# A change to a kernel

A Trainium2 kernel in raw Bass. Each change is traced through the code before it is run; then its result is given, and at the end why.

## The inputs

From the reference program:

~~~python
D_MODEL = 1024
BATCH = 1
SEQ = 512
DEPTH = 2
N_A_LAYERS = DEPTH // 2
N_B_LAYERS = DEPTH - N_A_LAYERS
D_FF = 2816
RMS_EPS = 1e-6
RWKV_HEAD_DIM = 64
RWKV_HEADS = D_MODEL // RWKV_HEAD_DIM
D_DECAY_LORA = 64
D_AAA_LORA = 64
D_MV_LORA = 32
D_GATE_LORA = 64
GN_EPS = 64e-5
DIL_GROUPS = ((128, 1), (512, 4), (2048, 16))
N_GROUPS = len(DIL_GROUPS)
ATTN_HEAD_DIM = 64
ATTN_HEADS = D_MODEL // ATTN_HEAD_DIM
Q_WIDTH = N_GROUPS * ATTN_HEADS * ATTN_HEAD_DIM
NEG_INF = -1e30
kernel_name = "rwkv7_yoco_dilated_macaron"
_drawn_inputs = setup_inputs
def setup_inputs(seed: int = 0) -> dict:
    key = jax.random.key(seed)
    ks = iter(jax.random.split(key, 40))
    f32 = jnp.float32
    D, F, NA, NB = D_MODEL, D_FF, N_A_LAYERS, N_B_LAYERS
    H, N = RWKV_HEADS, RWKV_HEAD_DIM
    def nrm(shape, scale):
        return jax.random.normal(next(ks), shape, f32) * scale
    def gain(shape):
        return 1.0 + nrm(shape, 0.02)
    def unif(shape, lo, hi):
        return jax.random.uniform(next(ks), shape, f32, lo, hi)
    return {
        "x": nrm((BATCH, SEQ, D), 1.0),
        "ffn_norm": gain((DEPTH, 2, D)),
        "ffn_w_in": nrm((DEPTH, 2, D, 2 * F), D ** -0.5),
        "ffn_w_out": nrm((DEPTH, 2, F, D), F ** -0.5),
        "mix_norm": gain((DEPTH, D)),
        "rwkv_mu": unif((NA, 6, D), 0.0, 1.0),
        "rwkv_w_rkv": nrm((NA, 3, D, D), D ** -0.5),
        "rwkv_w0": unif((NA, D), -5.0, -1.0),
        "rwkv_w1": nrm((NA, D, D_DECAY_LORA), D ** -0.5),
        "rwkv_w2": nrm((NA, D_DECAY_LORA, D), 0.1 * D_DECAY_LORA ** -0.5),
        "rwkv_a0": nrm((NA, D), 0.1),
        "rwkv_a1": nrm((NA, D, D_AAA_LORA), D ** -0.5),
        "rwkv_a2": nrm((NA, D_AAA_LORA, D), 0.5 * D_AAA_LORA ** -0.5),
        "rwkv_v0": 1.0 + nrm((NA - 1, D), 0.1),
        "rwkv_v1": nrm((NA - 1, D, D_MV_LORA), D ** -0.5),
        "rwkv_v2": nrm((NA - 1, D_MV_LORA, D), 0.5 * D_MV_LORA ** -0.5),
        "rwkv_g1": nrm((NA, D, D_GATE_LORA), D ** -0.5),
        "rwkv_g2": nrm((NA, D_GATE_LORA, D), D_GATE_LORA ** -0.5),
        "rwkv_k_k": 0.85 + nrm((NA, D), 0.05),
        "rwkv_k_a": 1.0 + nrm((NA, D), 0.05),
        "rwkv_r_k": nrm((NA, H, N), 0.1),
        "rwkv_ln_w": gain((NA, D)),
        "rwkv_ln_b": nrm((NA, D), 0.02),
        "rwkv_w_o": nrm((NA, D, D), D ** -0.5),
        "kv_norm": gain((D,)),
        "w_kv": nrm((D, 2 * Q_WIDTH), D ** -0.5),
        "k_norm": gain((N_GROUPS, ATTN_HEAD_DIM)),
        "attn_w_q": nrm((NB, D, Q_WIDTH), D ** -0.5),
        "q_norm": gain((NB, N_GROUPS, ATTN_HEAD_DIM)),
        "attn_w_o": nrm((NB, ATTN_HEADS * ATTN_HEAD_DIM, D), (ATTN_HEADS * ATTN_HEAD_DIM) ** -0.5),
    }
def setup_inputs(seed=0):
    import zlib
    import numpy as np
    out = dict(_drawn_inputs(seed))
    spreads = {}
    factors = {'ffn_norm': 3.323,
     'mix_norm': 2.884,
     'rwkv_w1': 8.0,
     'rwkv_w2': 8.0,
     'rwkv_k_k': 3.06,
     'rwkv_ln_w': 5.329,
     'rwkv_ln_b': 5.223,
     'kv_norm': 8.0,
     'k_norm': 8.0,
     'q_norm': 8.0}
    for name, (base, spread) in spreads.items():
        noise = np.random.default_rng([zlib.crc32(name.encode()), seed]).standard_normal(out[name].shape)
        drawn = base * np.exp(spread * noise) if base else spread * noise
        out[name] = __import__('jax').numpy.asarray(drawn.astype(out[name].dtype))
    for name, factor in factors.items():
        out[name] = (out[name] * factor).astype(out[name].dtype)
    return out
~~~

## The kernel

This version passes the check below. Parts that the changes do not touch are left out, as marked.

~~~python
from contextlib import ExitStack
import numpy as np
import concourse.bass as bass
from concourse import mybir
F32 = mybir.dt.float32
F32R = mybir.dt.float32r
ALU = mybir.AluOpType
ACT = mybir.ActivationFunctionType
AX = mybir.AxisListType
BF16 = mybir.dt.bfloat16
NEG = -1e30
P = 128
SLOTS = 4
LEAD = SLOTS - 1
# ... lines 15 to 33 left out
def rwkv_steps(pairs, chunks):
    order = []
    for entry in ORDER.split():
        place, n = entry.split(".")
        at = max(place.find("+"), place.find("-"))
# ... lines 39 to 56 left out
def build(nc, a, out, lo=0, upto=99):
    x_in = a["x"]
    _, T, D = x_in.shape
    KT = D // P
    FF = a["ffn_w_out"].shape[2]
    FT = FF // P
# ... lines 63 to 69 left out
    with ctx:
# ... lines 71 to 84 left out
        x, w_hi, ident, ones, par, stat, umask, lmask, ident2, head_ind = tensors(
# ... lines 86 to 88 left out
        (w_raw,) = tensors(ctx, w_raw=((SLOTS, CHUNK), F32))
# ... lines 90 to 93 left out
        (w_lo,) = tensors(ctx, w_lo=((SLOTS, CHUNK), F32R))
# ... lines 95 to 99 left out
        with ExitStack() as c:
# ... lines 101 to 111 left out
            wt_lo, wt_hi, gate, up, part = tensors(
                c, wt_lo=((SLOTS, 3, 2, P), F32R), wt_hi=((SLOTS, 3, 2, P), F32R), gate=((2, T), F32), up=((2, T), F32),
# ... lines 114 to 116 left out
        with ExitStack() as c:
            with ExitStack() as c1:
                lora_wa, lora_g, _, h, mixed, mix_hi, mix_lo, k_sq = tensors(
                    c1, lora_wa=((2, KT, P), F32), lora_g=((KT, P), F32), c1_gap=((32,), F32), h=((KT, T + 1), F32), mixed=((4, T), F32),
# ... lines 121 to 223 left out
        w_lo_ready = sem("w_lo_ready")
# ... lines 225 to 243 left out
        wt_step, wt_ready, wt_lo_ready, sums_step, normed_hi_ready, normed_lo_ready, product_done, snapshot = [sem(n) for n in (
            "wt_step", "wt_ready", "wt_lo_ready", "sums_step", "normed_hi_ready", "normed_lo_ready", "product_done", "snapshot")]
# ... lines 246 to 261 left out
             "attn_const", "negmax_ready", "scores_done", "p_ready", "pv_done", "converted", "merged",
             "exps_ready", "w_spread", "weighted", "o_hi_ready", "o_lo_ready", "spread_source", "picked_done")]
        u_copied = [sem(f"u_copied{f}") for f in range(2)]
        turn_done = [sem(f"turn_done{i}") for i in range(2)]
# ... lines 266 to 275 stand in the diff
            return [(src[:, h * 512:(h + 1) * 512], lambda slot, h=h: slot[:, h * 512:(h + 1) * 512])
                    for h in range(2)]
        def column_halves(srcs):
            return [(src, lambda slot, h=h: slot.rearrange("p (kt n) -> p kt n", kt=2)[:, :, h * 256:(h + 1) * 256])
                    for h, src in enumerate(srcs)]
        def split_hi(act, c, i=None, step=0):
            s = c % SLOTS
            for h in range(2):
                act.wait_ge(w_landed[s][h], plus((c // SLOTS + 1) * 16, i, step * 16 // SLOTS))
            if i is not None or c >= SLOTS:
                act.wait_ge(w_used, plus(c - SLOTS + 1, i, step))
            act.activation(w_hi[:, s, :], w_raw[:, s, :], ACT.Copy).then_inc(w_hi_ready, 1)
        def split_lo(pool, c, i=None, step=0):
            s = c % SLOTS
            pool.wait_ge(w_hi_ready, plus(c + 1, i, step))
            pool.tensor_tensor(w_lo[:, s, :], w_raw[:, s, :], w_hi[:, s, :].bitcast(F32),
                               ALU.subtract).then_inc(w_lo_ready, 1)
        def split_hi_run(act, c, n):
            if n >= 2 * SLOTS:
                with act.Fori(0, n // SLOTS) as i:
# ... lines 296 to 300 left out
        def split_lo_run(pool, c, n):
            if n >= 2 * SLOTS:
                with pool.Fori(0, n // SLOTS) as i:
                    for u in range(SLOTS):
                        split_lo(pool, c + u, i, SLOTS)
                c, n = c + n // SLOTS * SLOTS, n % SLOTS
            for u in range(n):
                split_lo(pool, c + u)
        def products(pe, o, s, w0, x_hi, x_lo, start, stop):
            hi, lo = w_hi[:, s, w0:w0 + P], w_lo[:, s, w0:w0 + P]
# ... lines 311 to 313 left out
        def products_turned(pe, o, s, w0, x_hi, x_lo, start, stop):
            hi, lo = w_hi[:, s, w0:w0 + 512], w_lo[:, s, w0:w0 + 512]
# ... lines 316 to 320 left out
        def update_dve(dve, ph):
# ... lines 322 to 338 left out
            def low(i):
                m = ph["order"][i]
                dve.wait_ge(xg_hi_ready, KT * p + i + 1)
                dve.scalar_tensor_tensor(xg_lo[:, m], x[:, m], col(ph["gain"], m), xg_hi[:, m].bitcast(F32),
                                         ALU.mult, ALU.subtract).then_inc(xg_lo_ready, 1)
# ... lines 344 to 371 left out
        def update_act(act, ph, first=0, end=KT):
            u, p, st = ph["x"], ph["prep"], ph["stat"]
            for i in range(first, end):
# ... lines 375 to 384 left out
                if u == 0 and i % 2 == 1 and i < 2 * LEAD - 2:
# ... lines 386 to 388 left out
        def mean_square_pe(pe, ph, b):
# ... lines 390 to 392 left out
            ts = slice(b * P, (b + 1) * P) if b < TB else slice(b - TB, T, TB)
# ... lines 394 to 437 left out
        PLAIN = 2
        TILES = FT - 2 * PLAIN
        WT_CHUNKS = 2 * TILES
        AHEAD = 6
        NORMED_STEPS = KT + 4
        C11, C21, C12, P5 = range(4)
        P1_DONE, P5_DONE, P6_DONE, P2_DONE, P7_DONE = range(1, 6)
        first, second = slice(0, HT), slice(HT, T)
        def seven_bank(n, m):
            return bank[4 * (n % 2) + m][:, 0:HT]
        def hid_at(f):
            return f - AHEAD if f >= AHEAD else f + FT - AHEAD
        def seven_start(ph):
            return ph["c0"] + PLAIN * G_CHUNKS
        def out_start(ph):
            return seven_start(ph) + WT_CHUNKS
        def ffn_load(sp, ph):
            n, c0 = ph["n"], ph["c0"]
            w_in = a["ffn_w_in"][n // 2, n % 2].rearrange("(kt p) (h n) -> p kt h n", p=P, h=2)
            w_out = a["ffn_w_out"][n // 2, n % 2]
            def group(g, js=range(G_CHUNKS)):
                for j in js:
                    load_chunk(sp, c0 + g * G_CHUNKS + j, column_halves([
                        w_in[:, 2 * j:2 * j + 2, h, g * 256:(g + 1) * 256] for h in range(2)]))
# ... lines 462 to 465 left out
            if ph["update"] is None:
                for gi in range(len(KV_GROUPS) - 2, len(KV_GROUPS)):
                    store_group(sp, plan[KV_PHASE - lo], gi)
# ... lines 469 to 481 stand in the diff
                for u in range(SLOTS):
                    load_chunk(sp, c1 + SLOTS + u, row_halves(
                        w_out[bass.ds(i * (SLOTS * P) + (SLOTS + AHEAD + u) * P, P), :]), i, SLOTS)
            for k in range(4 * SLOTS, FT):
                f = (k + AHEAD) % FT
                load_chunk(sp, c1 + k, row_halves(w_out[f * P:(f + 1) * P, :]))
        def weight_blocks(s):
            raw = w_raw[:, s, :].rearrange("p (a b g n) -> p a b g n", a=2, b=2, g=2)
            return raw[:, :, 0, 0, :], raw[:, :, 0, 1, :], raw[:, :, 1, 0, :], raw[:, :, 1, 1, :]
        def weight_sums(dve, ph, q, i=None):
            c, at = seven_start(ph) + q, ph["nth"] * WT_CHUNKS + q
            s = c % SLOTS
            for h in range(2):
                dve.wait_ge(w_landed[s][h], plus((c // SLOTS + 1) * 16, i, 16))
            dve.wait_ge(w_used, plus(c - SLOTS + 1, i, SLOTS))
            b11, b12, b21, b22 = weight_blocks(s)
            t1, t2, t4 = (wt[:, s, n] for n in range(3))
            dve.tensor_tensor(t1, b12, b11, ALU.subtract).then_inc(wt_step, 1)
            dve.wait_ge(wt_step, plus(2 * at + 1, i, 2 * SLOTS))
            dve.tensor_tensor(t2, b22, t1, ALU.subtract).then_inc(wt_step, 1)
            dve.tensor_tensor(b12, b22, b12, ALU.subtract)
            dve.wait_ge(wt_step, plus(2 * at + 2, i, 2 * SLOTS))
            dve.tensor_tensor(t4, b21, t2, ALU.subtract).then_inc(wt_ready, 1)
        def weight_sums_lo(dve, ph, q, i=None):
# ... lines 506 to 512 stand in the diff
            act.wait_ge(wt_ready, plus(at + 1, i, SLOTS))
            act.wait_ge(w_used, plus(c - SLOTS + 1, i, SLOTS))
            act.activation(wt_hi[:, s], wt[:, s], ACT.Copy)
            act.activation(w_hi[:, s, :], w_raw[:, s, :], ACT.Copy).then_inc(w_hi_ready, 1)
        def normed_dve(dve, ph):
# ... lines 518 to 522 left out
            at = NORMED_STEPS * ph["nth"] + KT
            dve.wait_ge(sums_step, at)
            dve.tensor_tensor(s1, a21, a22, ALU.add).then_inc(sums_step, 1)
            dve.tensor_tensor(a21, a11, a21, ALU.subtract).then_inc(sums_step, 1)
            dve.wait_ge(sums_step, at + 1)
            dve.tensor_tensor(s2, s1, a11, ALU.subtract).then_inc(sums_step, 1)
            dve.wait_ge(sums_step, at + 3)
            dve.tensor_tensor(s4, a12, s2, ALU.subtract).then_inc(sums_step, 1)
        def normed_halves(t):
            return [t[:, 2 * h:2 * h + 2, e] for e in (1, 0) for h in range(2)]
        def normed_his(act, ph, part_of):
            places = list(zip(normed_halves(xa_hi), normed_halves(xa))) + [(xs_hi[:, n], xs[:, n]) for n in range(3)]
            act.wait_ge(sums_step, NORMED_STEPS * ph["nth"] + NORMED_STEPS)
            for dst, src in places[part_of]:
                act.activation(dst, src, ACT.Copy).then_inc(normed_hi_ready, 1)
        def normed_lo_dve(dve, ph):
            for n, (dst, src, hi) in enumerate(zip(normed_halves(xa_lo), normed_halves(xa), normed_halves(xa_hi))):
                dve.wait_ge(normed_hi_ready, 7 * ph["nth"] + n + 1)
                dve.tensor_tensor(dst, src, hi.bitcast(F32), ALU.subtract).then_inc(normed_lo_ready, 1)
        def normed_lo_pool(pool, ph):
            pool.wait_ge(sums_step, NORMED_STEPS * ph["nth"] + NORMED_STEPS)
            for n in range(3):
                pool.wait_ge(normed_hi_ready, 7 * ph["nth"] + 5 + n)
                pool.tensor_tensor(xs_lo[:, n], xs[:, n], xs_hi[:, n].bitcast(F32), ALU.subtract).then_inc(normed_lo_ready, 1)
        def hid_slot(k):
            return (hid_first[:, 0, k], hid_first[:, 1, k]) if k < 2 else (hid_hl[:, 0, (k - 2) % SLOTS], hid_hl[:, 1, (k - 2) % SLOTS])
        def hid_source(k, i=None):
            return hid[:, k] if i is None else hid[:, bass.ds(plus(k, i, SLOTS), 1), :].rearrange("p a t -> p (a t)")
        def hid_high(act, ph, k, i=None):
            base, c1 = ph["nth"] * FT, out_start(ph)
            act.wait_ge(hid_done, base + min(k + AHEAD + 1, FT) if k < AHEAD else base + FT)
            if k >= 2:
                act.wait_ge(w_used, plus(c1 + max(k - SLOTS + 1, 0) if k >= AHEAD else c1, i, SLOTS))
            act.activation(hid_slot(k)[0], hid_source(k, i), ACT.Copy).then_inc(hid_hi_ready, 1)
        def hid_low(dve, ph, k, i=None):
            base = ph["nth"] * FT
            hi, low = hid_slot(k)
            dve.wait_ge(hid_hi_ready, plus(base + k + 1, i, SLOTS))
            dve.tensor_tensor(low, hid_source(k, i), hi.bitcast(F32), ALU.subtract).then_inc(hid_lo_ready, 1)
        def ffn_act(act, ph):
            c0, base = ph["c0"], ph["nth"] * FT
            cs, c1 = seven_start(ph), out_start(ph)
            def silu(t):
                act.wait_ge(gate_scaled, 2 * PLAIN * ph["nth"] + t + 1)
                act.activation(gate[:, t % 2], gate[:, t % 2], ACT.Silu).then_inc(silu_done, 1)
            def his(q, i=None):
                if q < WT_CHUNKS:
                    weight_his(act, ph, q, i)
                else:
                    split_hi(act, c1 + q - WT_CHUNKS)
            def copy(n, product, dst, src, i=None):
                act.wait_ge(product_done, plus(5 * (ph["nth"] * TILES + n) + product, i, 10))
                act.activation(dst, src, ACT.Copy).then_inc(snapshot, 1)
            def second_silu(n, i=None):
                act.wait_ge(w_used, plus(cs + 2 * n + 2, i, SLOTS))
                act.activation(gate[:, n % 2, second], seven_bank(n, C21), ACT.Silu).then_inc(silu_done, 1)
            def frame(n, i=None):
                his(2 * n + 2, i)
                copy(n, P1_DONE, seven_bank(n, C21), seven_bank(n, C11), i)
                if n == 0:
                    for t in range(2 * PLAIN - 2, 2 * PLAIN):
# ... lines 584 to 590 left out
                if n == 0:
                    act.wait_ge(hid_done, base + 2 * PLAIN - 1)
# ... lines 593 to 598 left out
            normed_his(act, ph, slice(0, 4))
# ... lines 600 to 602 left out
            normed_his(act, ph, slice(4, 7))
# ... lines 604 to 610 left out
            for n in range(TILES - 2, TILES):
# ... lines 612 to 614 left out
            split_hi(act, c1 + 2)
            second_silu(TILES - 1)
            split_hi(act, c1 + 3)
            hid_high(act, ph, 2)
            hid_high(act, ph, 3)
            for j in range(SLOTS, AHEAD):
                split_hi(act, c1 + j)
                hid_high(act, ph, j)
            with act.Fori(0, 3) as i:
                for u in range(SLOTS):
                    split_hi(act, c1 + AHEAD + u, i, SLOTS)
                    hid_high(act, ph, AHEAD + u, i)
            for j in range(AHEAD + 3 * SLOTS, FT + LEAD):
                if c1 + j < CHUNKS:
                    split_hi(act, c1 + j)
                if j < FT:
                    hid_high(act, ph, j)
        def ffn_dve(dve, ph):
            c0, base = ph["c0"], ph["nth"] * FT
            cs = seven_start(ph)
            def times(t, f, dst, i=None):
                dve.wait_ge(silu_done, plus(base + t + 1, i, 2))
                dve.wait_ge(up_scaled, plus(base + t + 1, i, 2))
# ... lines 638 to 647 left out
            def ups(n, i=None):
                f = n % 2
                dve.wait_ge(snapshot, plus(4 * (ph["nth"] * TILES + n + 1), i, 8))
                dve.wait_ge(w_used, plus(cs + 2 * n + 2, i, SLOTS))
                dve.tensor_tensor(up[:, f, first], seven_bank(n, C12), part[:, f, 0], ALU.add)
                dve.tensor_tensor(up[:, f, second], seven_bank(n, P5), part[:, f, 1], ALU.add).then_inc(up_scaled, 1)
            def seven_times(n, i=None):
                t = 2 * PLAIN + n
                if i is None:
                    times(t, n % 2, hid[:, hid_at(t)])
                else:
                    times(t, n % 2, hid[:, bass.ds(plus(t - AHEAD, i, 2), 1), :].rearrange("p a t -> p (a t)"), i)
            def frame(n, i=None):
                if n < TILES - 1:
                    weight_sums(dve, ph, 2 * n + 3, i)
                if n == 0:
                    plain_scaled(PLAIN - 1)
                elif n > 0:
                    ups(n - 1, i)
                if n < TILES - 1:
                    weight_sums_lo(dve, ph, 2 * n + 2, i)
                if n == 0:
                    plain_times(PLAIN - 1)
                elif n > 0:
                    seven_times(n - 1, i)
                if n < TILES - 1:
                    weight_sums_lo(dve, ph, 2 * n + 3, i)
                if n < TILES - 2:
# ... lines 676 to 687 left out
            with dve.Fori(0, TILES // 2 - 3) as i:
                for u in range(2):
                    frame(4 + u, i)
            for n in range(TILES - 2, TILES):
# ... lines 692 to 694 left out
            ups(TILES - 1)
            seven_times(TILES - 1)
            for k in range(2, AHEAD):
                hid_low(dve, ph, k)
            with dve.Fori(0, 3) as i:
                for u in range(SLOTS):
                    hid_low(dve, ph, AHEAD + u, i)
            for k in range(AHEAD + 3 * SLOTS, FT):
                hid_low(dve, ph, k)
        def ffn_pool(pool, ph):
# ... lines 705 to 712 stand in the diff
            if ph["update"] is None:
                pe.wait_ge(v_even, 2 * (KEYS_GROUPS - 1))
                pe.wait_ge(v_odd, 2 * (KEYS_GROUPS - 1))
# ... lines 716 to 722 stand in the diff
                        k = 2 * j + kk
                        if first:
                            pe.wait_ge(xg_lo_ready, KT * ph["prep"] + place(ph, k) + 1)
# ... lines 726 to 735 left out
            def product(n, q, o, weight, tokens, js=(0, 1), start=False):
                for j in js:
                    c = cs + 2 * n + j
# ... lines 739 to 746 left out
            def own(at):
                return lambda s, e: (w_hi[:, s, e * 512 + at * P:e * 512 + (at + 1) * P],
                                     w_lo[:, s, e * 512 + at * P:e * 512 + (at + 1) * P])
            def summed(w):
                return lambda s, e: (wt_hi[:, s, w, e], wt_lo[:, s, w, e])
# ... lines 752 to 755 left out
            b11, t3, b21, b22 = (own(at) for at in range(4))
            t1, t2, t4 = (summed(w) for w in range(3))
            a11, a12, s3, a22 = normed(0, first), normed(1, first), normed(0, second), normed(1, second)
            s1, s2, s4 = (token_sums(w) for w in range(3))
            def seven(n, i=None):
                def read(count):
# ... lines 762 to 773 stand in the diff
                product(n, q, c11, b21, a12).then_inc(product_done, 1)
                read(2)
                product(n, q, c21, t3, s3).then_inc(product_done, 1)
                product(n, q, c12, b22, s4, js=(0,))
# ... lines 778 to 786 left out
            for n in range(2):
                seven(n)
            with pe.Fori(0, TILES // 2 - 1) as i:
                for u in range(2):
# ... lines 791 to 797 stand in the diff
                    if start and m % 4 == 0:
                        pe.wait_ge(hid_done, base + FT - (0 if m >= 4 else 1))
                    last = products(pe, bank[m][:, :], c % SLOTS, m * P, hi, low, start, stop)
                    if stop and m < KT - 1:
# ... lines 802 to 805 left out
            with pe.Fori(0, 3) as i:
                for u in range(SLOTS):
                    rows(AHEAD + u, i=i)
            for k in range(AHEAD + 3 * SLOTS, FT):
                rows(k, stop=k == FT - 1)
# ... lines 811 to 891 left out
        def mix_lo_dve(dve, n):
            s = n % RING
            dve.wait_ge(mix_hi_ready, n + 1)
            dve.tensor_tensor(mix_lo[:, s], mixed[:, s], mix_hi[:, s].bitcast(F32),
                              ALU.subtract).then_inc(mix_lo_ready, 1)
# ... lines 897 to 899 left out
        def scale_lora_dve(dve):
# ... lines 901 to 910 left out
            for (_, own), (_, shifted) in zip(lora_places(1), lora_places(0)):
                dve.tensor_tensor(own, own, shifted, ALU.subtract).then_inc(rwkv_const, 1)
        def before_rwkv_dve(dve, ph):
# ... lines 914 to 924 left out
            dve.wait_ge(w_used, ph["c0"] - FT)
# ... lines 926 to 929 left out
        def rwkv_load(sp, ph):
# ... lines 931 to 933 left out
            sp.wait_ge(w_used, c0 - FT)
# ... lines 935 to 1001 left out
        def value_halves(m, odd):
# ... lines 1003 to 1005 left out
            for hh in range(2):
                dst = slice((1 - hh) * CH, (2 - hh) * CH)
# ... lines 1008 to 1049 left out
        def rwkv_project_dve(dve, ph):
# ... lines 1051 to 1070 left out
            for n in range(RING, MIX_TILES):
                mix_dve(dve, n)
                mix_lo_dve(dve, n)
                if n == 2 * KT + LEAD:
# ... lines 1075 to 1085 left out
        def rwkv_project_pe(pe, ph):
# ... lines 1087 to 1096 left out
                        mean_square_pe(pe, ph, b)
                if k == 4:
                    spread_pe(pe, ph)
# ... lines 1100 to 1106 stand in the diff
                        if m < 3:
                            pe.wait_ge(lora_scaled, (1, 3, 2)[m])
                    elif k == 0:
                        pe.wait_ge(projection_copied, 8 * (i - 1) + m + 1)
                    if i < 2:
                        last = products(pe, bank[m][:, :], s, m * P, mix_hi[:, slot], mix_lo[:, slot], k == 0, k == KT - 1)
                    else:
                        last = products_turned(pe, bank[m][:, :], s, m % 2 * 512,
                                               mix_hi[:, slot, m // 2 * P:m // 2 * P + P],
                                               mix_lo[:, slot, m // 2 * P:m // 2 * P + P], k == 0, k == KT - 1)
# ... lines 1117 to 1170 left out
        def work_free(pe, q, w):
            b, before = work_place[q, w]
            if before > 0:
                after_read(pe, *work_order[taken[b][before - 1]])
        def work_full(eng, q, *names):
            if q >= 0:
                eng.wait_ge(work_done, max(work_at[q, w] for w in names) + 1)
        def read_work(ins, q, w):
            ins.then_inc(work_read[read_at[q, w][0]], 1)
        def after_read(eng, q, w):
            if q >= 0:
                engine, n = read_at[q, w]
                eng.wait_ge(work_read[engine], n)
        def need(eng, name, q, n=None):
            per = EVENTS[name]
            if q >= 0 and per * q + (per if n is None else n) > 0:
                eng.wait_ge(S[name], per * q + (per if n is None else n))
        def done(ins, name):
            ins.then_inc(S[name], 1)
        def head(hh):
            return slice(hh * CH, (hh + 1) * CH)
# ... lines 1192 to 1206 left out
        def values_copied(eng, m):
            eng.wait_ge(v_even_copied, 2 * (m + 1))
            eng.wait_ge(v_odd_copied, 2 * (m + 1))
# ... lines 1210 to 1644 left out
        def ylo_pool(pool, q, _):
            need(pool, "y_hi", q)
            done(pool.tensor_tensor(y_lo[:, q], ys[:, :], y_hi[:, q].bitcast(F32), ALU.subtract), "y_lo")
        def ylast_dve(dve, q, _):
            need(dve, "y_hi", q)
            done(dve.tensor_tensor(y_lo[:, q], ys[:, :], y_hi[:, q].bitcast(F32), ALU.subtract), "y_lo")
# ... lines 1651 to 1699 left out
        def rwkv_act(act, ph):
# ... lines 1701 to 1706 left out
            split_hi_run(act, ph["c0"] + 3 * KT + SLOTS, min(KT - 1, CHUNKS - ph["c0"] - 3 * KT - SLOTS))
# ... lines 1708 to 1714 left out
        def rwkv_pool(pool, ph):
            pool_masks(pool)
            split_lo_run(pool, ph["c0"] + LEAD, KT)
            pool.memset(inorms_padded, 0.0).then_inc(sel_ready, 1)
            split_lo_run(pool, ph["c0"] + KT + LEAD, KT)
            pool_select(pool, ph)
            split_lo(pool, ph["c0"] + 2 * KT + LEAD)
            pool.wait_ge(projection_copied, 8 + 1)
            for step in (kp_pool, bkb_pool, bkk_pool, rk_pool):
                step(pool, 0, 0)
            split_lo_run(pool, ph["c0"] + 2 * KT + RING, KT - RING)
            for kind, q, n in steps:
                if kind == "wolo":
                    need(pool, "y", q - 1)
                    need(pool, "join", q)
                    split_lo(pool, ph["c0"] + 3 * KT + n)
# ... lines 1731 to 1733 left out
            split_lo_run(pool, ph["c0"] + 3 * KT + 2, min(KT + LEAD - 2, CHUNKS - ph["c0"] - 3 * KT - 2))
        def rwkv_pe(pe, ph):
            rwkv_project_pe(pe, ph)
            values_copied(pe, 2)
            c0 = ph["c0"] + 3 * KT
# ... lines 1739 to 1745 stand in the diff
                        need(pe, "yt", PAIRS_H - 1)
                    if k == 0 and m == 2:
                        after_read(pe, *work_order[taken[2][-1]])
# ... lines 1749 to 1766 left out
        COLS = 512
# ... lines 1768 to 1780 left out
        def qkv_source(kind, g, hf, j):
            w, first = (a["attn_w_q"][0], 0) if kind == "q" else (a["w_kv"], 0 if kind == "k" else NG * D)
            first += g * D + hf * COLS
            return [(w[(2 * j + kk) * P:(2 * j + kk + 1) * P, first:first + COLS],
                     lambda slot, kk=kk: slot[:, kk * COLS:(kk + 1) * COLS]) for kk in range(2)]
        def qkv_load(sp, ph):
            n_v = 0
            for gi, grp in enumerate(ph["groups"]):
                for j in range(QKV_CHUNKS):
                    load_chunk(sp, ph["c0"] + gi * QKV_CHUNKS + j, qkv_source(*grp, j))
# ... lines 1791 to 1820 left out
        def regroup_dve(dve, ph, gi):
            if gi != first_regrouped(ph) - 1:
                return
            for k in range(KT):
                dve.wait_ge(xg_hi_ready, KT * ph["prep2"] + k + 1)
                dve.scalar_tensor_tensor(regrouped(xg_lo[:, k]), strided(x[:, k]), col(ph["gain"], k),
                                         regrouped(xg_hi[:, k].bitcast(F32)), ALU.mult, ALU.subtract).then_inc(xg_lo_ready, 1)
# ... lines 1828 to 1841 left out
                    last = pe.transpose(bank[4 * (gi % 2) + b][:, r * P:(r + 1) * P], raw[:, b, r * P:(r + 1) * P],
                                        ident[:, :])
                last.then_inc(group_turned, 1)
        def qkv_pe(pe, ph):
# ... lines 1846 to 1852 stand in the diff
                            pe.wait_ge(xg_lo_ready, KT * ph["prep"] + k + 1)
                        if gi == first_regrouped(ph):
                            pe.wait_ge(xg_lo_ready, KT * ph["prep2"] + k + 1)
                        for b in range(TB):
# ... lines 1857 to 1864 left out
                            ts = slice(b * P, (b + 1) * P)
# ... lines 1866 to 1881 left out
        def qkv_act(act, ph):
            act.wait_ge(root_ready, ph["cols"] + 1)
            for gi, (kind, g, hf) in enumerate(ph["groups"]):
# ... lines 1885 to 1888 left out
                for j in range(QKV_CHUNKS - last_group):
                    if end - QKV_CHUNKS + SLOTS + j < CHUNKS:
# ... lines 1891 to 1918 left out
        def stores_before(ph, gi):
            return sum(1 for i in range(gi) if i % 2 == gi % 2)
# ... lines 1921 to 1981 left out
        def qkv_pool(pool, ph):
            c = ph["c0"] + LEAD
            n = min(len(ph["groups"]) * QKV_CHUNKS, CHUNKS - c)
            if ph["groups"] is KV_GROUPS:
                split_lo_run(pool, c, n)
                return
            steps = attn_mask_steps(pool)
            pool.wait_ge(x_new, KT * (ph["x"] + 1))
            for t in range(max(n, len(steps))):
                if t < n:
# ... lines 1992 to 1998 stand in the diff
        NU = len(UNITS_A)
        WO_ORDER = (4, 5, 6, 7, 0, 1, 2, 3)
        def attn_mask_steps(pool):
            causal, band = masks_f[:, 0], masks_f[:, 1]
# ... lines 2003 to 2053 left out
        def load_wo(sp, ph, j):
            k, first = j % SLOTS * 2, 0 if j >= SLOTS else COLS
            load_chunk(sp, ph["c0"] + len(Q_GROUPS) * QKV_CHUNKS + j, [
                (a["attn_w_o"][0, (k + kk) * P:(k + kk + 1) * P, first:first + COLS],
                 lambda slot, kk=kk: slot[:, kk * COLS:(kk + 1) * COLS]) for kk in range(2)])
        def score_bank(i, hh):
            return bank[2 * (i % 2) + hh]
        def scores_pe(pe, i):
# ... lines 2062 to 2068 left out
            for b in (2 * half, 2 * half + 1):
                blk = slice(b * P, (b + 1) * P)
# ... lines 2071 to 2074 left out
                for g, (k0, k1) in parts:
                    at = (b % 2) * 256 + (P if g == 2 or f == 0 and b == 0 else 0)
                    for hh in range(2):
                        rows = slice(hh * HD, (hh + 1) * HD)
                        last = pe.matmul(score_bank(i, hh)[:, at:at + (k1 - k0) * P], q_all[rows, q, g, blk],
# ... lines 2080 to 2092 left out
        def pv_pe(pe, i):
# ... lines 2094 to 2102 left out
            for e in range(2):
                b = 2 * half + e
                for kb in range(2):
                    if f == 0 and b == 0 and kb == 0:
                        continue
                    for hh in range(2):
                        cols = slice(hh * HD, (hh + 1) * HD)
# ... lines 2110 to 2124 left out
        BATCHES = ((0, HEADS - 2, 0, 7), (HEADS - 2, HEADS, 2 * HEADS - 4, 3))
# ... lines 2126 to 2131 left out
        def pick_dve(dve, n):
            h0, h1, at, to = BATCHES[n]
            cols = 2 * (h1 - h0)
            dve.wait_ge(converted, n + 1)
            for b in range(TB):
                dve.tensor_tensor(picked[:, b, at:at + cols], bank[to][:, b * P:b * P + TB * cols].rearrange(
                    "p (r c) -> p c r", r=TB), onehot[:, :].unsqueeze(1).to_broadcast([P, cols, TB]), ALU.mult
                    ).then_inc(picked_done, 1)
        def differences_dve(dve, n):
            h0, h1, at, _ = BATCHES[n]
            cols = 2 * (h1 - h0)
            neg0, neg1 = sums[:, 0, :, 0, h0:h1], turned[:, :, at:at + h1 - h0]
            dve.wait_ge(picked_done, TB * (n + 1))
            dve.tensor_reduce(turned[:, :, at:at + cols], picked[:, :, at:at + cols, :], AX.X, ALU.add).then_inc(merged, 1)
# ... lines 2146 to 2148 left out
            dve.tensor_tensor(joint[:, 1, :, h0:h1], joint[:, 0, :, h0:h1], neg0, ALU.subtract).then_inc(merged, 1)
            dve.tensor_tensor(joint[:, 2, :, h0:h1], joint[:, 0, :, h0:h1], neg1, ALU.subtract).then_inc(merged, 1)
# ... lines 2151 to 2154 left out
        def weights_dve(dve, n):
            h0, h1, at, _ = BATCHES[n]
            sum0, sum1 = sums[:, 0, :, 1, h0:h1], turned[:, :, at + h1 - h0:at + 2 * (h1 - h0)]
# ... lines 2158 to 2169 left out
        def attn_pe(pe, ph):
# ... lines 2171 to 2173 left out
            for i in range(2, NU + 2):
# ... lines 2175 to 2184 left out
                    convert_pe(pe, 0)
                if i == NU:
                    pe.wait_ge(p_ready, 4 * NU)
# ... lines 2188 to 2194 stand in the diff
                    if k == KT - 1 and m % 4 != 3:
                        last.then_inc(out_done, 1)
                if kk == 1:
# ... lines 2198 to 2224 left out
        def attn_act(act, ph):
            qkv_act(act, ph)
            for i in range(1, NU + 1):
                if i < NU:
                    exps_act(act, i)
                if i == SLOTS:
                    split_hi(act, ph["c0"] + len(Q_GROUPS) * QKV_CHUNKS + LEAD)
# ... lines 2232 to 2237 left out
            c = ph["c0"] + len(Q_GROUPS) * QKV_CHUNKS + LEAD
# ... lines 2239 to 2250 left out
            for q in range(PAIRS_H):
# ... lines 2252 to 2257 left out
                if q in (5, 7) and c + q // 2 - 1 < CHUNKS:
                    split_hi(act, c + q // 2 - 1)
            if c + 3 < CHUNKS:
                split_hi(act, c + 3)
            update_act(act, ph["next"], 0, 4)
            split_hi_run(act, c + 4, min(KT - 4, CHUNKS - c - 4))
# ... lines 2264 to 2270 left out
        def attn_dve(dve, ph):
# ... lines 2272 to 2298 left out
            def low(q):
                dve.wait_ge(o_hi_ready, q + 1)
                dve.tensor_tensor(o_hl[:, q, 1], q_all[:, q, 0], o_hl[:, q, 0].bitcast(F32),
                                  ALU.subtract).then_inc(o_lo_ready, 1)
# ... lines 2303 to 2358 left out
        plan = [ffn(0, 1.0), mix0, ffn(1, 1.0), kv, ffn2, attn, ffn(3, 1.0)][lo:upto]
        plan += [dict(gain=None, scale=0.5 if "n" in plan[-1] else 1.0, stats=0, chunks=0)]
        c, u, p, st, ssqs, cols, rstds, outs, ffns, before = 0, 0, 0, 0, 0, 0, 0, 0, 0, None
        for ph in plan:
# ... lines 2363 to 2390 left out
            before = ph
            ph["nth"] = ffns
            ffns += "n" in ph
        CHUNKS = c
# ... lines 2395 to 2455 left out
~~~

## The check

Each version is built for the chip and then run in the instruction-level simulator with its race detector on. The run must end, and the outputs must be finite and agree with the reference within bounds. A version can fail by a data race, a semaphore race, a deadlock, NaN or inf, wrong values, a read of memory that it has not written, or a refusal by the build. The simulator fills memory that was never written with NaN and refuses most reads of bytes that still belong to an earlier tile.

## Change 1, to the kernel above

~~~diff
--- before.py
+++ after.py
@@ -266,10 +266,17 @@
         turn_read = [sem(f"turn_read{i}") for i in range(2)]
         def plus(const, i, step):
             return const if i is None else i * step + const
+        def wait_lo(eng, c, i=None, step=0):
+            starts = [seven_start(ph) for ph in plan if "n" in ph]
+            before = sum(min(max(c + 1 - s, 0), WT_CHUNKS) for s in starts)
+            if any(s <= c < s + WT_CHUNKS for s in starts):
+                eng.wait_ge(wt_lo_ready, plus(before, i, step))
+            else:
+                eng.wait_ge(w_lo_ready, plus(c + 1 - before, i, step))
         def load_chunk(sp, c, halves, i=None, step=0):
             s = c % SLOTS
             if i is not None or c >= SLOTS:
-                sp.wait_ge(w_lo_ready, plus(c - SLOTS + 1, i, step))
+                wait_lo(sp, c - SLOTS, i, step)
             for h, (src, place) in enumerate(halves):
                 sp.dma_start(place(w_raw[:, s, :]), src).then_inc(w_landed[s][h], 16)
         def row_halves(src):
@@ -469,13 +476,19 @@
             for g in range(1, PLAIN):
                 group(g)
             cs, c1 = seven_start(ph), out_start(ph)
-            with sp.Fori(0, TILES // 2) as i:
+            def seven_tile(n, i=None):
+                at = (n + 2 * PLAIN) * P
+                tile = slice(at, at + P) if i is None else bass.ds(plus(at, i, 2 * P), P)
+                for j in range(2):
+                    load_chunk(sp, cs + 2 * n + j, [
+                        (w_in[:, 4 * j:4 * j + 4, h, tile],
+                         lambda slot, h=h: slot.rearrange("p (kt g n) -> p kt g n", kt=4, g=2)[:, :, h, :])
+                        for h in range(2)], i, SLOTS)
+            for u in range(2):
+                seven_tile(u)
+            with sp.Fori(0, TILES // 2 - 1) as i:
                 for u in range(2):
-                    for j in range(2):
-                        load_chunk(sp, cs + 2 * u + j, [
-                            (w_in[:, 4 * j:4 * j + 4, h, bass.ds((i * 2 + (u + 2 * PLAIN)) * P, P)],
-                             lambda slot, h=h: slot.rearrange("p (kt g n) -> p kt g n", kt=4, g=2)[:, :, h, :])
-                            for h in range(2)], i, SLOTS)
+                    seven_tile(2 + u, i)
             for k in range(SLOTS):
                 load_chunk(sp, c1 + k, row_halves(w_out[(k + AHEAD) * P:(k + AHEAD + 1) * P, :]))
             with sp.Fori(0, 3) as i:
@@ -506,7 +519,8 @@
             c = seven_start(ph) + q
             s = c % SLOTS
             dve.wait_ge(w_hi_ready, plus(c + 1, i, SLOTS))
-            dve.tensor_tensor(wt_lo[:, s], wt[:, s], wt_hi[:, s].bitcast(F32), ALU.subtract).then_inc(wt_lo_ready, 1)
+            dve.tensor_tensor(wt_lo[:, s], wt[:, s], wt_hi[:, s].bitcast(F32), ALU.subtract)
+            dve.tensor_tensor(w_lo[:, s, :], w_raw[:, s, :], w_hi[:, s, :].bitcast(F32), ALU.subtract).then_inc(wt_lo_ready, 1)
         def weight_his(act, ph, q, i=None):
             c, at = seven_start(ph) + q, ph["nth"] * WT_CHUNKS + q
             s = c % SLOTS
@@ -705,8 +719,9 @@
             for c in range(ph["c0"] + LEAD, seven_start(ph)):
                 split_lo(pool, c)
             normed_lo_pool(pool, ph)
-            cs = seven_start(ph)
-            split_lo_run(pool, cs, min(WT_CHUNKS + FT + LEAD, CHUNKS - cs))
+            c1 = out_start(ph)
+            wait_lo(pool, c1 - 1)
+            split_lo_run(pool, c1, min(FT + LEAD, CHUNKS - c1))
         def ffn_pe(pe, ph):
             c0, base = ph["c0"], ph["nth"] * FT
             cs, c1 = seven_start(ph), out_start(ph)
@@ -716,7 +731,7 @@
             def group(c, g, half, first=False):
                 for j in range(G_CHUNKS):
                     s = (c + j) % SLOTS
-                    pe.wait_ge(w_lo_ready, c + j + 1)
+                    wait_lo(pe, c + j)
                     if j == 0 and g > 0 and base + g > 1:
                         pe.wait_ge(up_scaled, base + 2 * (g - 1))
                     for kk in range(2):
@@ -762,12 +777,11 @@
                     pe.wait_ge(snapshot, plus(4 * (ph["nth"] * TILES + n) + count, i, 8))
                 q = 2 * n
                 c11, c21, c12, p5 = (seven_bank(n, m) for m in (C11, C21, C12, P5))
-                pe.wait_ge(w_lo_ready, plus(cs + q + 2, i, SLOTS))
+                wait_lo(pe, cs + q + 1, i, SLOTS)
                 if n == 0:
                     pe.wait_ge(normed_lo_ready, 7 * (ph["nth"] + 1))
                 pe.wait_ge(hid_done, base + 2 if n == 0 else plus(base + n + 3, i, 2))
                 product(n, q, c11, b11, a11, start=True).then_inc(product_done, 1)
-                pe.wait_ge(wt_lo_ready, plus(ph["nth"] * WT_CHUNKS + q + 2, i, SLOTS))
                 product(n, q, p5, t1, s1, start=True).then_inc(product_done, 1)
                 read(1)
                 product(n, q, c21, t2, s2).then_inc(product_done, 1)
@@ -791,7 +805,7 @@
                     seven(2 + u, i)
             def rows(k, start=False, stop=False, i=None):
                 c = c1 + k
-                pe.wait_ge(w_lo_ready, plus(c + 1, i, SLOTS))
+                wait_lo(pe, c, i, SLOTS)
                 pe.wait_ge(hid_lo_ready, plus(base + k + 1, i, SLOTS))
                 hi, low = hid_slot(k)
                 for m in range(KT):
@@ -1100,7 +1114,7 @@
             def row(i, k, ms):
                 t = i * KT + k
                 s, slot = (c0 + t) % SLOTS, t % RING
-                pe.wait_ge(w_lo_ready, c0 + t + 1)
+                wait_lo(pe, c0 + t)
                 pe.wait_ge(mix_lo_ready, t + 1)
                 for m in ms:
                     if k == 0 and i == 0:
@@ -1739,7 +1753,7 @@
             assert c0 % SLOTS == 2
             early, late = (3, 4, 2, 6, 7, 5), SCAN_BANKS
             def wo_rows(k, ms):
-                pe.wait_ge(w_lo_ready, c0 + k + 1)
+                wait_lo(pe, c0 + k)
                 need(pe, "y_lo", k)
                 for m in ms:
                     if k == 0 and m == 5:
@@ -1846,7 +1860,7 @@
             for gi, grp in enumerate(ph["groups"]):
                 for j in range(QKV_CHUNKS):
                     c = ph["c0"] + gi * QKV_CHUNKS + j
-                    pe.wait_ge(w_lo_ready, c + 1)
+                    wait_lo(pe, c)
                     for kk in range(2):
                         k = 2 * j + kk
                         if gi == 0:
@@ -1992,7 +2006,7 @@
                     split_lo(pool, c + t)
                 if t < len(steps):
                     if t < n:
-                        pool.wait_ge(w_lo_ready, c + t + 1)
+                        wait_lo(pool, c + t)
                     steps[t]().then_inc(attn_mask_step, 1)
                     pool.wait_ge(attn_mask_step, t + 1)
         UNITS_A = [(q, f, half) for q in range(PAIRS_H) for f in range(2) for half in range(2)]
@@ -2188,7 +2202,7 @@
                     convert_pe(pe, 1)
             c0 = ph["c0"] + len(Q_GROUPS) * QKV_CHUNKS
             def wo_row(j, kk, k, m0):
-                pe.wait_ge(w_lo_ready, c0 + j + 1)
+                wait_lo(pe, c0 + j)
                 for m in range(m0, m0 + 4):
                     last = products(pe, bank[m][:, :], (c0 + j) % SLOTS, kk * COLS + m % 4 * P,
                                     o_hl[:, k, 0], o_hl[:, k, 1], k == 0, k == KT - 1)
~~~

### Trace

1. The hunks, in order.
 - `wait_lo` is new. It counts on `wt_lo_ready` for chunks inside a seven-product block and on `w_lo_ready` otherwise; `load_chunk` uses it.
 - `ffn_load` peels the first two tiles out of the SP loop (`w_raw`, `w_landed`).
 - `weight_sums_lo` gains a DVE write of `w_lo[:, s, :]`, and the `wt_lo_ready` increment moves onto it.
 - `ffn_pool` no longer splits the 36 block chunks; it waits, then starts at `c1`.
 - The waits in `group`, `seven`, `rows`, `row`, `wo_rows`, `qkv_pe`, the Pool mask steps and `wo_row` become `wait_lo`. `seven` loses its separate `wt_lo_ready` wait.

2. Constants: FT = 2816/128 = 22, TILES = 18, WT_CHUNKS = 36, SLOTS = 4, AHEAD = 6. `ph["nth"]` counts phases with "n", the same test as `starts`.

3. Counts in `wait_lo`. Pool increments `w_lo_ready` once per chunk outside a block; DVE increments `wt_lo_ready` once per chunk inside.
 - For c = cs+q, `before` is 36·nth + q + 1: the DVE total after that chunk.
 - For c = c1+k, `before` is 36(nth+1), and the wait is c + 1 − 36(nth+1): Pool's ordinal.
 - At c = cs−1 the current block adds 0. At c = c1−1 it adds 36 and the test `s <= c < s + WT_CHUNKS` holds.
 
 Names resolve at call time: `plan`, `seven_start` and `WT_CHUNKS` are closure names of the build scope, and `plan` gets its `c0` values at line 2359 on. The call sites printed lie in per-engine functions; where those are invoked is left out.

4. Do loops cross from one semaphore to the other? The classification uses only the first-trip c.
 - SP seven loop: chunks cs+4..cs+7 wait on cs..cs+3, plus 4i, i = 0..7. The last trip waits on cs+28..cs+31, all inside. The old loop from trip 0 would have straddled; the peeled tiles 0 and 1 load cs..cs+3 and wait on cs−4..cs−1 by `w_lo_ready`.
 - Static c1+k, k = 0..3, wait on cs+32..cs+35: `wt_lo_ready` 36·nth+33..36.
 - SP loop of 3: c1+4+u waits on c1+u, plus 4i: outside.
 - PE `seven`: loop from n = 2, c = cs+5 and cs+7, eight trips, ending at cs+35. Threshold 36·nth + q + 2, exactly that of the removed `wt_lo_ready` wait.
 - PE `rows` loop: from c1+6, three trips, outside.
 
 No printed loop crosses.

5. Peeled addresses. Tile n takes column (n+4)·128. Static: 512 and 640. Loop: (2+u+4)·128 + 256i, so 768, 896, up to 2560 and 2688 at i = 7; the last run ends at 2816 = F. The slots c%4 repeat because each trip is four chunks. Shapes match the old ones.

6. Does DVE read finished data for the new `w_lo` write? `w_raw` b12 was rewritten by DVE in `weight_sums`; ACT waits `wt_ready`, incremented by the later t4, then writes `w_hi` and increments `w_hi_ready`. DVE waits `w_hi_ready` ≥ c+1 before both subtracts. The Trainium skill warns that a DVE read after a DVE write is unsafe without a semaphore; the chain through ACT supplies one. The b12 write has no increment of its own, but VectorE's queue is strict FIFO and t4 follows it. Operands are full-partition SBUF, F32 inputs with an F32R output, as in `normed_lo_dve`; legal.

7. The first subtract, into `wt_lo`, now has no increment. Is it finished when the second one increments? The two sit consecutively on VectorE, which the Trainium skill gives as a strict FIFO whose next instruction ordinarily starts after the pipe empties. The second is a 1024-element instruction, and its update fires on completion, so it covers the first. It does not read the first's output. Closed.

8. Old contents of `w_lo[s]`. The reader is PE on c−4. ACT's `weight_his` waits `w_used` ≥ c−3 before `w_hi_ready`, so DVE is behind that read. The old Pool writer of c−4 is behind PE's `wait_lo`. In the other direction, Pool at c1 overwrites DVE's slot: `wait_lo(pool, c1 - 1)` orders it after every DVE write, and `split_lo`'s `w_hi_ready` ≥ c1+1 follows ACT's `w_used` wait for the PE reads.

9. Old contents of `w_raw[s]`. SP's DMA for c+4 waits on the DVE count for c. Readers of c: `weight_sums` (earlier on DVE, upstream of `wt_ready`), ACT's `w_hi` copy (before `w_hi_ready`), the new subtract (the incrementing instruction itself). All are behind the count. `w_landed[s][h]` therefore has one transfer in flight per slot, and its waiters for c passed before the next was issued; no mixed increments.

10. Could SP, now waiting on DVE, close a cycle? Frame n begins with `weight_sums(2n+3)`, whose load needs the low part of 2n−1, done in frame n−2. Its `w_used` ≥ cs+2n needs tile n−1, whose low parts 2n−2 and 2n−1 also come from frame n−2. Take n = 8: chunk 19 needs 15, finished in frame 6. The lines after `if n < TILES - 2:` are left out; a sum of 2n+4 there would need the low part of 2n, from frame n−1. The prologue lines are left out too, but PE tile 0 already needed `wt_lo_ready` 36·nth+2, so low parts 0 and 1 had to come without waiting for tile 0's results. The loads cs..cs+3 need only Pool's plain chunks.

11. The tail. DVE frame 16 gives low parts 34 and 35. ACT's frame 17 splits c1 and c1+1, whose loads need 32 and 33 from frame 15; c1+2 and c1+3 need frame 16. DVE frame 16 needs ACT's `his` 34 and 35, issued before those splits. Pool's block wait depends on DVE, and nothing in the printed DVE frames waits for Pool's c1 chunks. PE `rows` starts after `seven`. No cycle appears.

12. Pool coverage. It splits c0+3..cs−1, then c1..c1+24 (25, or up to CHUNKS). The old run from cs of 61 chunks also ended at c1+24, so the next phase's start at `c0 + LEAD` = c1+25 fits. Its loop of six trips plus one uses `w_hi_ready` absolute chunk counts, still incremented for every chunk.

13. Remaining readers. Every printed `w_lo_ready` wait was converted. Removing Pool's w_lo wait from `seven` leaves `normed_lo_ready` to order Pool's `xs_lo`; that wait stays. The RWKV phase reuses the region after `w_used` ≥ c0−FT, which comes after all seven products and hence after DVE's and ACT's writes of the weight parts.

14. Weighing. No fault is found. The riskiest new access is DVE writing `w_lo` slots that Pool also writes; `dve.wait_ge(w_hi_ready, plus(c + 1, i, SLOTS))` closes it on entry and `wait_lo(pool, c1 - 1)` on exit. Residual risk lies in the omitted prologue and frame lines, as a deadlock. The forecast is a pass.

Verdict before the run: it passes the check (chance of passing: 88 in 100).

### Result

The version passed the check.

## Why change 1 passed

A near version failed with a semaphore race:

~~~text
SemaphoreRace: DVE (I-5769) increments semaphore 179:w_lo_ready from 8 to 9 and is not ordered after SP (I-22485)'s wait for it >= 7, which can be met by Pool (I-1340) (incremented it to 7) and also by this update: on hardware the wait may pass after either.
~~~

From that version to this one (the hunks that bear on the fault; 8 others are left out):

~~~diff
--- before.py
+++ after.py
@@ -267,8 +267,15 @@
         def plus(const, i, step):
             return const if i is None else i * step + const
+        def wait_lo(eng, c, i=None, step=0):
+            starts = [seven_start(ph) for ph in plan if "n" in ph]
+            before = sum(min(max(c + 1 - s, 0), WT_CHUNKS) for s in starts)
+            if any(s <= c < s + WT_CHUNKS for s in starts):
+                eng.wait_ge(wt_lo_ready, plus(before, i, step))
+            else:
+                eng.wait_ge(w_lo_ready, plus(c + 1 - before, i, step))
         def load_chunk(sp, c, halves, i=None, step=0):
             s = c % SLOTS
             if i is not None or c >= SLOTS:
-                sp.wait_ge(w_lo_ready, plus(c - SLOTS + 1, i, step))
+                wait_lo(sp, c - SLOTS, i, step)
             for h, (src, place) in enumerate(halves):
                 sp.dma_start(place(w_raw[:, s, :]), src).then_inc(w_landed[s][h], 16)
@@ -470,11 +477,17 @@
                 group(g)
             cs, c1 = seven_start(ph), out_start(ph)
-            with sp.Fori(0, TILES // 2) as i:
+            def seven_tile(n, i=None):
+                at = (n + 2 * PLAIN) * P
+                tile = slice(at, at + P) if i is None else bass.ds(plus(at, i, 2 * P), P)
+                for j in range(2):
+                    load_chunk(sp, cs + 2 * n + j, [
+                        (w_in[:, 4 * j:4 * j + 4, h, tile],
+                         lambda slot, h=h: slot.rearrange("p (kt g n) -> p kt g n", kt=4, g=2)[:, :, h, :])
+                        for h in range(2)], i, SLOTS)
+            for u in range(2):
+                seven_tile(u)
+            with sp.Fori(0, TILES // 2 - 1) as i:
                 for u in range(2):
-                    for j in range(2):
-                        load_chunk(sp, cs + 2 * u + j, [
-                            (w_in[:, 4 * j:4 * j + 4, h, bass.ds((i * 2 + (u + 2 * PLAIN)) * P, P)],
-                             lambda slot, h=h: slot.rearrange("p (kt g n) -> p kt g n", kt=4, g=2)[:, :, h, :])
-                            for h in range(2)], i, SLOTS)
+                    seven_tile(2 + u, i)
             for k in range(SLOTS):
                 load_chunk(sp, c1 + k, row_halves(w_out[(k + AHEAD) * P:(k + AHEAD + 1) * P, :]))
@@ -507,6 +520,6 @@
             s = c % SLOTS
             dve.wait_ge(w_hi_ready, plus(c + 1, i, SLOTS))
-            dve.tensor_tensor(wt_lo[:, s], wt[:, s], wt_hi[:, s].bitcast(F32), ALU.subtract).then_inc(wt_lo_ready, 1)
-            split_lo(dve, c, i, SLOTS)
+            dve.tensor_tensor(wt_lo[:, s], wt[:, s], wt_hi[:, s].bitcast(F32), ALU.subtract)
+            dve.tensor_tensor(w_lo[:, s, :], w_raw[:, s, :], w_hi[:, s, :].bitcast(F32), ALU.subtract).then_inc(wt_lo_ready, 1)
         def weight_his(act, ph, q, i=None):
             c, at = seven_start(ph) + q, ph["nth"] * WT_CHUNKS + q
@@ -708,5 +721,5 @@
             normed_lo_pool(pool, ph)
             c1 = out_start(ph)
-            pool.wait_ge(w_lo_ready, c1)
+            wait_lo(pool, c1 - 1)
             split_lo_run(pool, c1, min(FT + LEAD, CHUNKS - c1))
         def ffn_pe(pe, ph):
~~~

The easiest place to break was the completion count of the low halves. Inside a seven-product block `w_lo` is now written by DVE, outside it by Pool. If both engines increment `w_lo_ready` with no order between the increments or after the wait, a wait on a value can be met by either.

The near version did that: its `weight_sums_lo` called `split_lo(dve, c, i, SLOTS)`, which ends in `.then_inc(w_lo_ready, 1)`. The message shows DVE taking `w_lo_ready` from 8 to 9 while SP's wait for >= 7, meant for Pool's increment to 7, was not ordered before it. The rule behind it: an increment that a wait did not count makes a race when it is ordered neither after that wait nor after the increments that the wait counted, and the wait can also be met by it in place of one of those.

In this version DVE's subtract carries `.then_inc(wt_lo_ready, 1)`, so in the printed lines `w_lo_ready` is incremented only through `split_lo` on Pool, and `wt_lo_ready` only by DVE. `wait_lo` picks the semaphore by chunk and subtracts the block chunks from Pool's ordinal. `ffn_load` peels tiles 0 and 1 so that its loop waits only on block chunks cs to cs+31, one semaphore throughout. `wait_lo(pool, c1 - 1)` waits for all 36 DVE writes before Pool resumes.

The trace in hindsight. The forecast was right. Step 3 decided it: Pool's count on `w_lo_ready`, DVE's on `wt_lo_ready`, with `before` recounted as 36·nth + q + 1 inside a block. Step 4 adds that no printed loop crosses the boundary.

Step 13's "Removing Pool's w_lo wait from `seven`" holds in effect: that wait became `wait_lo(pe, cs + q + 1, i, SLOTS)`, which inside a block counts on DVE's `wt_lo_ready`, so the separate `wt_lo_ready` wait could go. Step 10 infers too much about low parts 0 and 1: the old `wt_lo_ready` wait stood after tile 0's first product, so it shows only that they did not wait for the later products.

Step 10 rested partly on left-out prologue and frame lines; the result settles its deadlock doubt for the simulator. Step 7's reliance on one increment for two DVE writes was accepted by the race detector; for the chip no run shows it.

To carry over. When part of a producer's work moves to another engine, check that each increment of a semaphore is ordered after the waits that do not count it or after the increments that those waits count, that every waiter's threshold is recounted, and that no loop's waits straddle the change of semaphore.
